# A change to a kernel

A Trainium2 kernel in raw Bass. Each change is traced through the code before it is run; then its result is given, and at the end why.

## The inputs

From the reference program:

~~~python
D_MODEL = 2048
BATCH = 1
SEQ = 256
DEPTH = 2
CHUNK = 64
N_META = 16
N_MIXERS = 2
N_S5_LAYERS = (DEPTH + 1) // 2
N_ATT_LAYERS = DEPTH // 2
EPS = 1e-6
S5_WIDTH = D_MODEL // 2
S5_GROUP = 16
S5_GROUPS = S5_WIDTH // S5_GROUP
S5_STATE = 64
DT_MIN = 1e-3
DT_MAX = 1e-1
HEAD_DIM = 64
N_HEADS = D_MODEL // HEAD_DIM
N_KV = N_HEADS // 8
GQA = N_HEADS // N_KV
Q_WIDTH = N_HEADS * HEAD_DIM
KV_WIDTH = N_KV * HEAD_DIM
WINDOW = 128
WINDOW_CHUNKS = WINDOW // CHUNK
REL_BUCKETS = 32
REL_MAX_DIST = 128
D_FF = 4 * D_MODEL
kernel_name = "hybrid_s5_swa_sink_streaming_trunk"
~~~

The reference program's inputs, by name, type and shape:

~~~text
x: float32 [1, 256, 2048]
meta_tokens: float32 [16, 2048]
norm_mix_gain: float32 [2, 2048]
norm_mlp_gain: float32 [2, 2048]
s5_w_in: float32 [1, 2048, 1024]
s5_log_dt: float32 [1, 64]
s5_a_re: float32 [1, 64, 64]
s5_a_im: float32 [1, 64, 64]
s5_b_re: float32 [1, 64, 64, 16]
s5_b_im: float32 [1, 64, 64, 16]
s5_c_re: float32 [1, 64, 16, 64]
s5_c_im: float32 [1, 64, 16, 64]
s5_d: float32 [1, 1024]
s5_w_glu: float32 [1, 1024, 1024]
s5_b_glu: float32 [1, 1024]
s5_w_out: float32 [1, 1024, 2048]
attn_w_qkv: float32 [1, 2048, 2560]
attn_q_gain: float32 [1, 64]
attn_k_gain: float32 [1, 64]
attn_sinks: float32 [1, 32]
attn_w_o: float32 [1, 2048, 2048]
rel_bias_table: float32 [32, 32]
mlp_w1: float32 [2, 2048, 8192]
mlp_w2: float32 [2, 8192, 2048]
~~~

## The kernel

This version passes the check below. Parts that the changes do not touch are left out, as marked.

~~~python
import math
from contextlib import ExitStack
import numpy as np
import concourse.bass as bass
from concourse import mybir
F32, F32R, I32 = mybir.dt.float32, mybir.dt.float32r, mybir.dt.int32
ACT, ALU, AX = mybir.ActivationFunctionType, mybir.AluOpType, mybir.AxisListType
D, NMETA, SEQ = 2048, 16, 256
L = NMETA + SEQ
KT = D // 128
EPS = 1e-6
WIDTH, GROUPS, GCH, STATE = D // 2, 64, 16, 64
CT = WIDTH // 128
PAIRS = GROUPS // 2
# ... lines 15 to 41 left out
V_GAIN, V_D, V_BGLU, V_QG, V_KG, NVEC = 0, 64, 72, 80, 81, 82
# ... lines 43 to 64 left out
def trunk(nc, x, meta, g_mix, g_mlp, w_in, log_dt, a_re, a_im, b_re, b_im, c_re, c_im, d_skip,
# ... lines 66 to 69 left out
    def sem(name):
        if name not in sems:
            sems[name] = ctx.enter_context(nc.semaphore(name))
        return sems[name]
    def sb(name, shape, dt=F32):
        return ctx.enter_context(nc.sbuf_tensor(name, shape, dt))
    def at(offset, name, shape, dt=F32):
        with ExitStack() as st:
            if offset:
                st.enter_context(nc.sbuf_tensor(f"below_{name}", [128, offset // 4], F32))
            return st.enter_context(nc.sbuf_tensor(name, shape, dt))
# ... lines 81 to 88 left out
    def view(ap, dims):
        return bass.AP(ap.tensor, ap.offset, [list(ap.ap[0])] + [list(d) for d in dims])
    with ctx:
        h = sb("h", [128, KT, L])
        raw = sb("raw", [128, RING, 2, 512])
        cst = sb("cst", [128, 6, 128])
        vecs = sb("vecs", [128, NVEC])
        hbglu = sb("hbglu", [128, 8])
        sinkb = sb("sinkb", [128, NH])
        var = sb("var", [128, L])
# ... lines 99 to 104 stand in the diff
        steps, mask8, mask16 = cst[:, 5, 0:25], cst[:, 5, 32:40], cst[:, 5, 40:56]
        HG, A0, AR, WS = 0, 34816, 52224, 139264
        whi = at(WS, "whi", [128, RING, 2, 512], F32R)
        wlo = at(WS + 16384, "wlo", [128, RING, 2, 512], F32R)
        hg_hi = at(HG, "hg_hi", [128, KT, L], F32R)
        hg_lo = at(HG + 17408, "hg_lo", [128, KT, L], F32R)
        a_hi = at(A0, "a_hi", [128, CT, L], F32R)
        a_lo = at(A0 + 8704, "a_lo", [128, CT, L], F32R)
        rbuf = at(AR, "rbuf", [128, 4, L])
        asq = at(AR + 4352, "asq", [128, 4, L])
        sqb = at(AR + 8704, "sqb", [128, 4, L])
        ssq = at(AR + 13056, "ssq", [128, 4, L])
        hg = at(HG, "hg", [128, KT, L])
        wb = at(HG + 17408, "wb", [128, CT, 2, 2, 128])
        gt = at(HG + 17408, "gt", [128, CT, 2, L], F32R)
        g_hi, g_lo = gt[:, :, 0, :], gt[:, :, 1, :]
# ... lines 121 to 126 stand in the diff
        braw = at(AR + 16384, "braw", [PAIRS, 2, 2 * STATE * GCH])
        bp = at(AR + 16384, "bp", [128, 2, 2, PAIRS * 32])
# ... lines 129 to 133 left out
        btmp = at(AR + 32768, "btmp", [128, 2, PAIRS, GCH])
        z = [at(A0 + 13056, "z0", [128, 2, 4 * CHUNKS]), at(AR + 37120, "z1", [128, 2, 4 * CHUNKS])]
        dssq = at(AR + 37120, "dssq", [128, 3, 128])
        biast = at(AR + 38656, "biast", [NH, NREL])
        oh = at(AR + 40000, "oh", [32, NREL])
        tbl = at(AR + 41344, "tbl", [32, NH])
        decay = [at(AR + 41472 + 2176 * k, f"decay{k}", [128, 4 * CHUNKS]) for k in range(2)]
# ... lines 141 to 159 stand in the diff
        bias_m = at(AR + 34816, "bias_m", [128, 2, NH, NMETA])
        qn = at(AR + 38912, "qn", [128, 4, SEQ])
        kk = at(AR + 43008, "kk", [128, NKV, 2, KEYS - 128 + CHUNK + SEQ])
        pnw = at(AR + 53760, "pnw", [128, HEADS, 128])
        pnm = at(AR + 57856, "pnm", [128, HEADS, NMETA])
# ... lines 165 to 169 left out
        vpad = at(AR + 67648, "vpad", [128, 2, NMETA + CHUNK + SEQ])
# ... lines 171 to 190 left out
        def load_half(sp, h0, i, src):
            if h0 >= RING:
                sp.wait_ge(sem("lo_split"), half(h0 - RING + 1, i))
            else:
                sp.wait_ge(sem("in_used"), N_IN - RING + h0 + 1)
            sp.dma_start(raw[:, h0 % RING, :, :], src).then_inc(s_raw[h0 % RING], 16)
        def split_hi(act, h0, i=None):
            k = h0 % RING
            n = 16 * ((N_IN + h0) // RING + 1)
            act.wait_ge(s_raw[k], n if i is None else n + 16 * (32 // RING) * i)
            if h0 >= RING:
                act.wait_ge(sem("half_used"), half(h0 - RING + 1, i))
            nc.scalar.activation(whi[:, k, :, :], raw[:, k, :, :], ACT.Copy).then_inc(sem("hi_split"), 1)
        def split_lo(dve, h0, i=None):
            k = h0 % RING
            dve.wait_ge(sem("hi_split"), half(h0 + 1, i))
            nc.vector.tensor_tensor(wlo[:, k, :, :], raw[:, k, :, :], whi[:, k, :, :],
                                    ALU.subtract).then_inc(sem("lo_split"), 1)
        def mm_half(pe, h0, i, bset, xh, xl, kt, cols, first, last, packed=False):
# ... lines 210 to 220 left out
        ALLT, REAL = slice(0, L), slice(NMETA, L)
        def mm_group(pe, h0, i, g0, gi, xh, xl, halves, cols, ready=None):
# ... lines 223 to 228 left out
        def norm_act(act, k, g, cols, written):
            act.wait_ge(*written)
            for t in range(4 * g, 4 * g + 4):
                last = nc.scalar.activation(gained[k][0][:, t, cols], h[:, t, cols], ACT.Copy,
                                            scale=vecs[:, V_GAIN + 16 * k + t:V_GAIN + 16 * k + t + 1])
# ... lines 234 to 236 left out
            nc.scalar.activation(sqb[:, :, cols], h[:, 4 * g:4 * g + 4, cols],
                                 ACT.Square).then_inc(sem("sq_ready"), 1)
# ... lines 239 to 249 left out
        def norm_pe(pe, k, bank, cols):
# ... lines 251 to 254 left out
            m.then_inc(sem("stat_ready"), 1)
        chain = [0]
        def link(ins):
            chain[0] += 1
            ins.then_inc(sem("dve_chain"), 1)
            nc.vector.wait_ge(sem("dve_chain"), chain[0])
        def newton(y, v, t):
            link(nc.vector.scalar_tensor_tensor(out=t, in0=v, scalar=-0.5, in1=y, op0=ALU.mult, op1=ALU.mult))
            link(nc.vector.tensor_tensor(t, t, y, ALU.mult))
            link(nc.vector.scalar_tensor_tensor(out=y, in0=t, scalar=1.5, in1=y, op0=ALU.add, op1=ALU.mult))
        def norm_var_dve(dve, k, cols):
            n = cols.stop - cols.start
            dve.wait_ge(sem("stat_ready"), k + 1)
# ... lines 268 to 283 stand in the diff
            h0, g0 = H + 32 * c, G + 6 * c
            atok = slice(0, cols.stop - cols.start)
            k = 1 + 2 * layer
            for g in range(2):
                def ready(j):
                    if c == 0 and g == 0 and j % 2 == 0:
                        pe.wait_ge(sem("hg_ready"), 4 * (k - 1) + j // 2 + 1)
                    if c == 0 and g == 0 and j == 6:
# ... lines 292 to 298 stand in the diff
                    if g == 0 and j % 2 == 0:
                        pe.wait_ge(sem("a_ready"), 16 * layer + 2 * c + j // 2 + 1)
                mm_group(pe, h0 + 16 + 4 * g, None, g0 + 2 + g, None, a_hi, a_lo, 4, atok, ready)
        def mm_wide(pe, h0, bset, kt, first, last):
            pe.wait_ge(sem("lo_split"), h0 + 1)
            k = h0 % RING
            for n in range(4):
                for t in range(2):
                    cols = slice(128 * n, 128 * n + 128)
# ... lines 308 to 312 left out
        def mlp1_pe(pe, c):
            h0, g0 = H_MLP1 + 32 * c, G_MLP1 + 6 * c
            for g in range(2):
                def ready(j):
                    if c == 0 and g == 0 and j % 2 == 0:
                        pe.wait_ge(sem("hg_ready"), 8 + j // 2 + 1)
                    if c == 0 and g == 0 and j == 6:
# ... lines 320 to 326 stand in the diff
                    mm_wide(pe, h0 + 8 * g + j, (g0 + g) % 2, 2 * j, j == 0, j == 7)
            for kk_, (g, j) in enumerate(W2_ORDER):
# ... lines 329 to 331 left out
                if j == 0 and c == 0:
                    for tb in range(2):
                        for t in range(4):
                            nc.tensor.matmul(acc[:, bank + tb, 128 * t:128 * t + 128],
                                             h[:, 4 * g + t, NMETA + 128 * tb:NMETA + 128 * tb + 128], ident,
# ... lines 337 to 397 left out
        def bias_load(eng, k):
# ... lines 399 to 403 left out
            else:
                pr, par = (k - 2) // 2, k % 2
                first = REL0 - NMETA - CHUNK * (2 * pr + par + 1) + 1
                eng.dma_start(bias_m[64 * par:64 * par + 64, pr, :, :],
                              bass.AP(bd.tensor, first, [[1, 64], [NREL, NH], [1, NMETA]])).then_inc(sem("bias_landed"), 16)
        def mlp_act(act, H, G, layer, c, i, cols, last_chunk):
            h0, g0 = (H + 32 * c, G + 6 * c) if i is None else (H, G)
            n = cols.stop - cols.start
            for j in range(32):
# ... lines 413 to 417 left out
                if layer == 0 and c == 0 and i is None and j in BIAS_AFTER:
                    if j == BIAS_AFTER[0]:
                        act.wait_ge(sem("bias_stored"), 16)
                        act.wait_ge(sem("g_ready"), CT)
                    bias_load(act, BIAS_AFTER.index(j))
                if ends in (0, 1):
                    cnt = 16 * layer + ends + (2 * c if i is None else 2 * i)
                    if layer:
# ... lines 426 to 428 left out
                        nc.scalar.activation(rbuf[:, :, 0:n], acc[:, low:low + 4, n:2 * n],
                                             ACT.Copy).then_inc(sem("low_part"), 1)
# ... lines 431 to 433 left out
                    nc.scalar.activation(asq[:, :, 0:n], rbuf[:, :, 0:n], ACT.Square).then_inc(sem("a_sq_ready"), 1)
                    act.wait_ge(sem("a_sq_ready"), cnt + 1)
                    nc.scalar.activation(a_hi[:, 4 * ends:4 * ends + 4, 0:n], asq[:, :, 0:n],
                                         ACT.Copy).then_inc(sem("a_hi_ready"), 1)
                if last_chunk and ends is not None and ends >= 2 and layer == 0:
                    norm_act(act, 2, ends - 2, ALLT, (sem("group_out"), g0 + ends + 1))
# ... lines 440 to 448 left out
        def _(sp):
            sp.dma_start(prow[:, 0, :], a_re[0].rearrange("(q g) p -> q (g p)", g=2)).then_inc(sem("par_landed"), 16)
            sp.dma_start(prow[:, 1, :], a_im[0].rearrange("(q g) p -> q (g p)", g=2)).then_inc(sem("par_landed"), 16)
            sp.dma_start(dtrow[:, :], log_dt[0].rearrange("(q g) -> q g", g=2)).then_inc(sem("par_landed"), 16)
            def x_block(b):
                for tb in range(2):
                    sp.dma_start(xs[:, tb, 512 * b:512 * b + 512],
                                 x[0, 128 * tb:128 * tb + 128, 512 * b:512 * b + 512]).then_inc(sem(f"x_landed{b}"), 16)
            def in_weights(k):
                g, j = k // 4, k % 4
                if k >= RING:
# ... lines 460 to 477 stand in the diff
                for g in range(n_groups):
                    for j in range(halves):
                        src = w[256 * j:256 * j + 256, col0 + 512 * g:col0 + 512 * g + 512]
                        load_half(sp, h0 + halves * g + j, None, src.rearrange("(t p) n -> p t n", p=128))
            def stream_mlp(H, layer):
                with sp.Fori(0, 8) as c:
                    for g in range(2):
                        for j in range(8):
                            src = w1[layer, 256 * j:256 * j + 256, bass.ds(c * 1024 + 512 * g, 512)]
                            load_half(sp, H + 8 * g + j, c, src.rearrange("(t p) n -> p t n", p=128))
# ... lines 488 to 493 left out
            stream(H_QKV, w_qkv[0], 1, 8, D)
            stream(H_QKV + 8, w_qkv[0], 4, 8)
            for k, (g, j) in enumerate(WO_ORDER):
                src = w_o[0, 256 * j:256 * j + 256, 512 * g:512 * g + 512]
                load_half(sp, H_WO + k, None, src.rearrange("(t p) n -> p t n", p=128))
            stream_mlp(H_MLP1, 1)
            for g in range(4):
                sp.wait_ge(sem("group_out"), G_MLP1 + 44 + g + 1)
                sp.dma_start(out[0].rearrange("(b p) n -> p b n", p=128)[:, :, 512 * g:512 * g + 512],
                             out_rows[:, :, 512 * g:512 * g + 512]).then_inc(sem("out_landed"), 16)
            sp.wait_ge(sem("out_landed"), 4 * 16)
# ... lines 505 to 510 stand in the diff
                m = tr(acc[:, 6, PAIRS * k:PAIRS * (k + 1)], prow[:, k, :], ident[0:PAIRS, 0:PAIRS])
            m.then_inc(sem("par_tr"), 1)
            pe.wait_ge(sem("gain_landed"), 16)
            tr(acc[:, 7, 0:KT], vrow[0:KT, :], ident[0:KT, 0:KT]).then_inc(sem("gain_tr"), 1)
            def x_unit(n):
                if n == 0:
                    pe.wait_ge(sem("ms_landed"), 16)
                if n % 2 == 0:
                    pe.wait_ge(sem(f"x_landed{n // 2}"), 32)
                if n >= 2:
                    pe.wait_ge(sem("x_out"), n - 1)
                for t in range(2):
                    k, bank = 2 * n + t, 2 + 2 * (n % 2) + t
                    tr(acc[:, bank, 0:NMETA], ms[:, 128 * k:128 * k + 128], ident[0:NMETA, 0:NMETA])
                    for tb in range(2):
                        m = tr(acc[:, bank, NMETA + 128 * tb:NMETA + 128 * tb + 128],
                               xs[:, tb, 128 * k:128 * k + 128], ident)
                m.then_inc(sem("x_tr"), 1)
            def b_turn(part):
                pe.wait_ge(sem("b_landed"), 32)
                pe.wait_ge(*((sem("par_out"), 1), (sem("gain_out"), 1))[part])
# ... lines 532 to 535 left out
            def c_turn(part):
                pe.wait_ge(sem(f"c_landed{part}"), 16 * 8)
# ... lines 538 to 542 left out
            def in_half(g, j):
                k = 4 * g + j
                if g == 0:
                    pe.wait_ge(sem("hg0_ready"), 2 * j + 2)
                if g == 1 and j == 0:
                    pe.wait_ge(sem("bc_ready"), 1)
                if g == 2 and j == 0:
                    pe.wait_ge(sem("kd_ready"), 1)
                if g == 3 and j == 0:
                    pe.wait_ge(sem("u_out"), 3)
                pe.wait_ge(s_raw[k % RING], 16 * (k // RING + 1))
                for n in range(2):
                    for t in range(4):
# ... lines 556 to 566 stand in the diff
            x_unit(6)
            x_unit(7)
# ... lines 569 to 594 stand in the diff
                pe.wait_ge(sem("bp_ready"), k // 2 + 1)
                for i in range(CT):
                    m = tr(acc[:, 2 + 2 * (k % 2) + i // 4, 128 * (i % 4):128 * (i % 4) + 128],
                           bp[:, k // 2, k % 2, 128 * i:128 * i + 128], ident)
# ... lines 599 to 601 left out
            in_half(1, 1)
            wb_turn(2)
            wb_turn(3)
            in_half(1, 2)
# ... lines 606 to 634 left out
            def s5_out(i):
# ... lines 636 to 647 left out
                pe.wait_ge(*((sem("zc_ready"), i + 1) if i < CT - 1 else (sem("zc_last"), 1)))
# ... lines 649 to 656 left out
            def glu_part(j, n0):
                pe.wait_ge(sem("g_ready"), 2 * j + 2)
                pe.wait_ge(sem("lo_split"), H_GLU + j + 1)
                if j == 0:
                    pe.wait_ge(*((sem("v_read"), CT) if n0 else (sem("u_out"), 4)))
                k = (H_GLU + j) % RING
                for n in range(n0, n0 + 2):
                    for t in range(2):
                        for p, (w, xx) in enumerate(((whi, g_hi), (whi, g_lo), (wlo, g_hi))):
                            m = nc.tensor.matmul(acc[:, n, 0:L], w[:, k, t, 128 * n:128 * n + 128], xx[:, 2 * j + t, :],
                                                 start=j == 0 and t == 0 and p == 0, stop=j == 3 and t == 1 and p == 2)
                if n0:
                    m.then_inc(sem("half_used"), 1)
            s5_in(0)
            responses()
# ... lines 672 to 678 stand in the diff
                for g, j in beside[i]:
                    in_half(g, j)
                if i >= 5:
                    glu_part(i - 5, 0)
# ... lines 683 to 693 stand in the diff
                def ready(j):
                    if g == 0 and j % 2 == 0:
                        pe.wait_ge(sem("z_ready"), j // 2 + 1)
                mm_group(pe, H_OUT + 4 * g, None, G_OUT + g, None, a_hi, a_lo, 4, ALLT, ready)
            for c in range(8):
                mlp_pe(pe, H_MLP0, G_MLP0, 0, c, ALLT)
# ... lines 700 to 739 left out
            def turn_probs(s):
# ... lines 741 to 748 left out
                tr(acc[:, 6, 128:256], pnm[:, :, :].rearrange("p a b -> p (a b)"),
                   ident).then_inc(sem("t_ready"), 1)
# ... lines 751 to 767 left out
            def attend(n, j):
# ... lines 769 to 778 left out
                    turn_probs(2 * n + 1)
                if j == 7 and n == NKV - 1:
# ... lines 781 to 787 stand in the diff
                    pe.wait_ge(sem("group_out"), G_QKV + g)
                if g == 2:
                    pe.wait_ge(sem("kv_read"), 1)
                def ready(j):
                    if g == 0 and j % 2 == 0:
                        pe.wait_ge(sem("hg_ready"), 4 + j // 2 + 1)
                    if g == 0 and j == 6:
                        pe.wait_ge(sem("group_out"), G_QKV)
                        norm_pe(pe, 2, STAT_BANK[2], ALLT)
# ... lines 797 to 807 left out
            for k, (g, j) in enumerate(WO_ORDER):
# ... lines 809 to 817 left out
                mm_half(pe, H_WO + k, None, WO_BANK[g], o_hi, o_lo, 2 * j, slice(0, SEQ), j == 0, j == 7, True)
# ... lines 819 to 821 left out
                mlp1_pe(pe, c)
        @block.scalar
# ... lines 824 to 832 stand in the diff
                b = 2 + 2 * (n % 2)
                for t in range(2):
                    op = nc.scalar.activation(hg[:, 2 * n + t, :], acc[:, b + t, 0:L], ACT.Copy,
                                              scale=vecs[:, 2 * n + t:2 * n + t + 1])
                op.then_inc(sem("hg0_ready"), 1)
                nc.scalar.activation(h[:, 2 * n:2 * n + 2, :], acc[:, b:b + 2, 0:L], ACT.Copy).then_inc(sem("x_out"), 1)
            def turns(src, dst_half, dst_full, ready, done):
                act.wait_ge(sem(ready), 1)
                nc.scalar.activation(dst_full, src, ACT.Sin, scale=SIN_FULL)
                nc.scalar.activation(dst_half, src, ACT.Sin, scale=SIN_FULL / 2).then_inc(sem(done), 1)
            def spread(dst, src, ready, n, done):
                act.wait_ge(sem(ready), n)
                for g in range(2):
                    ps = slice(64 * g, 64 * g + 64)
                    op = nc.scalar.activation(dst[ps, :, :].rearrange("p k (q g c) -> p k q g c", g=2, c=GCH)[:, :, :, g, :],
                                              src[ps, :, :, :], ACT.Copy)
                op.then_inc(sem(done), 1)
# ... lines 850 to 878 stand in the diff
                    act.wait_ge(sem("scan_ready"), i - 1)
                for a in range(4):
                    op = nc.scalar.activation(decay[i % 2][:, CHUNKS * a + 1:CHUNKS * (a + 1)], view(ones[:, 0:1], [[0, CHUNKS - 1]]), ACT.Copy,
                                              scale=prm[:, MAGT, 4 * i + a:4 * i + a + 1])
                op.then_inc(sem("decay_ready"), 1)
            def chunk_angles(k):
# ... lines 885 to 887 left out
                nc.scalar.activation(sinb[:, q, :], cosb[:, q, :], ACT.Sin, scale=SIN_FULL, bias=phase[:, 0:1])
                nc.scalar.activation(cosb[:, q, :], cosb[:, q, :], ACT.Abs, bias=phase[:, 1:2]).then_inc(sem("angle_abs"), 1)
                act.wait_ge(sem("angle_abs"), k + 1)
                nc.scalar.activation(cosb[:, q, :], cosb[:, q, :], ACT.Sin, scale=SIN_FULL,
                                     bias=phase[:, 2:3]).then_inc(sem("cos_ready"), 1)
            def wb_out(k):
                act.wait_ge(sem("wb_tr"), k + 1)
                b = 2 + 2 * (k % 2)
                nc.scalar.activation(wb[:, :, k // 2, k % 2, :],
                                     acc[:, b:b + 2, :].rearrange("p b (t n) -> p (b t) n", t=4),
# ... lines 898 to 903 stand in the diff
                                                  acc[:, 0:2, :].rearrange("p k (i q c) -> p k i q c", i=CT, c=GCH)[:, :, :, q, :],
                                                  ACT.Copy, scale=mask8[:, 2 * q + g:2 * q + g + 1])
# ... lines 906 to 916 left out
            for power in range(2):
# ... lines 918 to 925 stand in the diff
                nc.scalar.activation(thb[:, :, :], tb[:, :, :], ACT.Tanh, scale=math.sqrt(2 / math.pi)).then_inc(sem("th_ready"), 1)
# ... lines 927 to 933 stand in the diff
            for j in range(8):
                split_hi(act, H_GLU + j + RING)
                if j % 4 == 3:
# ... lines 937 to 940 left out
                    for n in range(4):
                        last = nc.scalar.activation(rbuf[:, n, :], acc[:, 4 * ((G_GLU + g) % 2) + n, 0:L], ACT.Tanh,
                                                    scale=0.5, bias=hbglu[:, 4 * g + n:4 * g + n + 1])
                    last.then_inc(sem("glu_tanh"), 1)
                    act.wait_ge(sem("group_out"), G_GLU + g + 1)
                    nc.scalar.activation(a_hi[:, 4 * g:4 * g + 4, :], rbuf[:, :, :], ACT.Copy,
                                         scale=0.5).then_inc(sem("z_hi_ready"), 1)
            for j in range(16):
                split_hi(act, H_OUT + j + RING)
                if j % 4 == 3:
                    norm_act(act, 1, j // 4, ALLT, (sem("group_out"), G_OUT + j // 4 + 1))
# ... lines 952 to 955 left out
            def inverse_root(v, y, ready, n, done):
# ... lines 957 to 959 left out
                nc.scalar.activation(y, y, ACT.Exp, scale=-0.5).then_inc(sem(done), 1)
            def q_squares(n):
                act.wait_ge(sem("group_out"), G_QKV + 2 + n)
                nc.scalar.activation(qsq[:, :, :], qn[:, :, :], ACT.Square).then_inc(sem("qsq_ready"), 1)
            def exps(s):
# ... lines 965 to 970 left out
                for hh in range(HEADS):
                    nc.scalar.activation(e[:, hh, :], p[:, hh, :], ACT.Exp, bias=small[:, b + 1, hh:hh + 1],
                                         accum_out=small[:, b + 3, hh:hh + 1])
                nc.scalar.activation(small[:, b + 4, :], small[:, b + 2, :], ACT.Exp).then_inc(sem("exp_ready"), 1)
            def turned(s):
# ... lines 976 to 978 left out
                nc.scalar.activation(ptm[:, :].rearrange("p (c q) -> p c q", q=CHUNK)[:, :, ::-1],
                                     acc[:, 6, 128:256].rearrange("p (c q) -> p c q", q=CHUNK),
                                     ACT.Copy).then_inc(sem("pt_ready"), 1)
            def out_rows(s):
                n, pr = s // 2, s % 2
                act.wait_ge(sem("o_made"), s + 1)
                nc.scalar.activation(o_sb[:, 4 * n:4 * n + 4, 128 * pr:128 * pr + 128],
                                     acc[:, 7, :].rearrange("p (t q) -> p t q", t=4), ACT.Copy).then_inc(sem("o_out"), 1)
            def out_hi(n):
# ... lines 988 to 990 left out
                nc.scalar.activation(o_hi[:, 4 * n:4 * n + 4, :], o_sb[:, 4 * n:4 * n + 4, :],
                                     ACT.Copy).then_inc(sem("o_hi_ready"), 1)
# ... lines 993 to 1003 left out
            for j in range(40):
# ... lines 1005 to 1012 left out
                if j == 7:
                    act.wait_ge(sem("group_out"), G_QKV + 1)
                    nc.scalar.activation(ksq[:, :, :], kvb[:, 0:2, :], ACT.Square).then_inc(sem("ksq_ready"), 1)
# ... lines 1016 to 1038 left out
        def _(pool):
# ... lines 1040 to 1043 left out
                pool.wait_ge(sem("pool_chain"), pchain[0])
            tt = nc.gpsimd.tensor_tensor
# ... lines 1046 to 1051 stand in the diff
                        src = c[0].rearrange("(t q g) c p -> t g q c p", t=4, g=2)[t, g]
                        pool.dma_start(craw[:, part, t, 64 * g:64 * g + 64], src).then_inc(sem(f"c_landed{part}"), 16)
# ... lines 1054 to 1060 left out
            pool.dma_start(sinkb[:, :], bass.AP(sinks.tensor, sinks.offset, [[0, 128], [1, NH]])).then_inc(sem("sink_landed"), 16)
# ... lines 1062 to 1070 left out
            pool.wait_ge(sem("cst_landed"), 16)
# ... lines 1072 to 1076 left out
            for i in range(CT - 1):
# ... lines 1078 to 1082 left out
                tt(zc[i % 2][:, :, :], z[i % 2][:, :, :], twice(cosb, i),
                   ALU.mult).then_inc(sem("zc_ready"), 1)
            pool.wait_ge(sem("g_ready"), CT)
# ... lines 1086 to 1092 left out
            for s in range(8):
# ... lines 1094 to 1099 left out
                tt(pnm[:, :, :], e_sb[s % 2][:, :, 128:KEYS], view(rd, [[1, HEADS], [0, NMETA]]),
                   ALU.mult).then_inc(sem("p_ready"), 1)
        @block.vector
# ... lines 1103 to 1108 stand in the diff
            dve.wait_ge(sem("par_landed"), 48)
            v.tensor_copy(prow[:, 2, :].rearrange("q (g p) -> q g p", g=2),
                          view(dtrow[:, :], [[1, 2], [0, STATE]])).then_inc(sem("dt_spread"), 1)
            dve.wait_ge(sem("par_tr"), 1)
            v.tensor_copy(prm[:, 0:3, :], acc[:, 6, 0:3 * PAIRS]).then_inc(sem("par_out"), 1)
            dve.wait_ge(sem("par_out"), 1)
            def exp_exact(dst, src):
                x_, k_, r_, q_ = P(T0), P(T1), P(T2), P(T3)
                link(ts(x_, src, -87.0, 88.0, ALU.max, ALU.min))
                link(ts(k_, x_, 1.4426950408889634, MAGIC, ALU.mult, ALU.add))
                link(ts(k_, k_, MAGIC, None, ALU.subtract))
# ... lines 1120 to 1144 left out
            def params_2():
                x_, k_, r_, q_, ki = P(T0), P(T1), P(T2), P(T3), P(T4).bitcast(I32)
                two, whole = P(AR2), P(AI2)
# ... lines 1148 to 1154 stand in the diff
                e = step(ts(k_, x_, 1.4426950408889634, MAGIC, ALU.mult, ALU.add))
                after(a)
                a = step(ts(whole, two, MAGIC, MAGIC, ALU.add, ALU.subtract))
                after(e)
                e = step(ts(k_, k_, MAGIC, None, ALU.subtract))
# ... lines 1160 to 1189 left out
                a = step(stt(out=angs[:, :, :], in0=angs[:, :, :], scalar=0.0, in1=angs[:, :, :],
# ... lines 1191 to 1193 left out
                step(ts(ki, k_, 127.0, None, ALU.add))
                after(e)
                e = step(stt(out=q_, in0=q_, scalar=1.0, in1=r_, op0=ALU.add, op1=ALU.mult))
# ... lines 1197 to 1202 stand in the diff
                tt(P(T1), P(T1), P(T2), ALU.add)
                dve.wait_ge(sem("turn_sines"), 1)
                link(tt(P(T0), P(SH), P(SH), ALU.mult))
                link(stt(out=P(T0), in0=P(T0), scalar=-2.0, in1=one, op0=ALU.mult, op1=ALU.add))
                tt(P(BRE), P(MAG), P(T0), ALU.mult)
                link(tt(P(BIM), P(MAG), P(SN), ALU.mult))
                v.reciprocal(P(T1), P(T1))
                link(tt(P(T2), P(BRE), one, ALU.subtract))
                tt(P(T3), P(T2), P(ARE), ALU.mult)
                link(tt(P(T4), P(BIM), P(AIM), ALU.mult))
# ... lines 1213 to 1227 left out
            def scale(dst, src, swapped, re, im, sign, done):
                f_re = view(P(re), [[0, 2], [1, PAIRS], [0, GCH]])
                f_im = view(P(im - 1), [[PAIRS, 2], [1, PAIRS], [0, GCH]]) if sign < 0 \
                    else view(P(im), [[-PAIRS, 2], [1, PAIRS], [0, GCH]])
                tt(dst[:, :, :, :], src, f_re, ALU.mult)
                link(tt(btmp[:, :, :, :], swapped, f_im, ALU.mult))
                tt(dst[:, :, :, :], dst[:, :, :, :], btmp[:, :, :, :], ALU.add).then_inc(sem(done), 1)
            def angle_sums(k):
                q = ANGLE_PART[k]
                n = q.stop - q.start
                tt(cosb[:, q, :].rearrange("p q (a b) -> p q a b", b=8),
                   view(angs[:, q, :], [[25, n], [1, 17], [0, 8]]),
                   view(angs[:, q, 17:18], [[25, n], [0, 17], [1, 8]]), ALU.add).then_inc(sem("angle_sum"), 1)
            def angle_wrap(k):
                dve.wait_ge(sem("angle_sum"), k + 1)
                flat = cosb[:, ANGLE_PART[k], :].rearrange("p q j -> p (q j)")
                stt(out=flat, in0=flat, scalar=1.0, in1=flat, op0=ALU.is_ge, op1=ALU.subtract).then_inc(sem("angle_ready"), 1)
            def u_out(g):
                dve.wait_ge(sem("in_used"), 4 * g + 4)
# ... lines 1247 to 1252 stand in the diff
            params_2()
            dve.wait_ge(sem("b_tr"), 2)
            scale(bc[0], acc[:, 6:8, :].rearrange("p k (c q) -> p k q c", c=GCH),
                  view(acc[:, 7, :], [[-512, 2], [1, PAIRS], [PAIRS, GCH]]), FRE, FIM, -1, "bc_ready")
# ... lines 1257 to 1277 stand in the diff
                     in1=vecs[:, V_KG:V_KG + 1], op0=ALU.mult, op1=ALU.mult))
            dve.wait_ge(sem("cos_ready"), 1)
            def rotate_in(i):
# ... lines 1281 to 1288 left out
                if i >= 2:
                    dve.wait_ge(sem("zc_ready"), i - 1)
# ... lines 1291 to 1302 left out
            def rotate_out(i):
# ... lines 1304 to 1313 left out
                if i == CT - 1:
                    tt(zc[i % 2][:, :, :], zz[:, :, :], twice(cosb, i),
                       ALU.mult).then_inc(sem("zc_last"), 1)
# ... lines 1317 to 1327 left out
            for s in range(CT + 2):
                if s == 2:
                    dve.wait_ge(sem("cos_ready"), 2)
                if s < CT:
# ... lines 1332 to 1334 left out
                if s >= 2:
                    s5_gelu(s - 2)
# ... lines 1337 to 1342 stand in the diff
                if s < CT:
# ... lines 1344 to 1353 stand in the diff
                    g = j // 4
                    if g:
                        dve.wait_ge(sem("z_ready"), 1)
                    dve.wait_ge(sem("g_ready"), CT)
# ... lines 1358 to 1389 left out
            def softmax_max(s):
# ... lines 1391 to 1399 left out
                tt(p[:, :, 128:KEYS], acc[:, 6, 0:128].rearrange("p (h k) -> p h k", k=NMETA),
                   view(root, [[1, HEADS], [0, NMETA]]), ALU.mult).then_inc(sem("s_read"), 1)
# ... lines 1402 to 1437 left out
            for j in range(40):
# ... lines 1439 to 1441 left out
                if j % 8 == 7:
# ... lines 1443 to 1453 left out
                    else:
                        if g > 1:
                            dve.wait_ge(sem("s_ready"), 2 * g - 2)
                        tt(qn[:, :, :].rearrange("p t (c q) -> p (t c) q", q=CHUNK)[:, :, ::-1],
                           acc[:, 0:2, :].rearrange("p b (c q) -> p (b c) q", q=CHUNK),
                           view(rstd[:, REAL], [[0, 4], [1, SEQ]]), ALU.mult).then_inc(sem("group_out"), 1)
# ... lines 1460 to 1462 left out
                if j == 9:
                    dve.wait_ge(sem("kv_stat"), 1)
                    ts(kv_[:, :, :], acc[:, 4:6, 0:L], EPS, None, ALU.add).then_inc(sem("kv_mean"), 1)
# ... lines 1466 to 1505 left out
def kernel(**inputs):
# ... lines 1507 to 1509 left out
    consts, onehot = shape_constants()
# ... lines 1511 to 1519 left out
~~~

## The check

Each version is built for the chip and then run in the instruction-level simulator with its race detector on. The run must end, and the outputs must be finite and agree with the reference within bounds. A version can fail by a data race, a semaphore race, a deadlock, NaN or inf, wrong values, a read of memory that it has not written, or a refusal by the build. The simulator fills memory that was never written with NaN and refuses most reads of bytes that still belong to an earlier tile. The race detector takes semaphore waits and drains, with what follows from them, as order. Queue order serves between TensorE's matmuls and transposes, except in the row-tile case below; on another engine it does not order a compute instruction's write after an earlier compute instruction's read, whatever the distance. It also counts as data races, when nothing orders them, two engines on one PSUM bank and 32-partition quadrant, reads included; two matmuls from different row tiles of one tiling mode into one bank and quadrant; and two Pool instructions in which different Q7 cores both read or both write the same 16 partitions, the cores being counted from each operand's start partition. A wait on an engine's compute instruction covers its earlier compute instructions. Most reads of SBUF or PSUM bytes last written under another tensor's name are refused, padding included.

## Change 1, to the kernel above

~~~diff
--- before.py
+++ after.py
@@ -99,6 +99,8 @@
         rs0 = sb("rs0", [128, L])
         rstd = sb("rstd", [128, L])
         phase = sb("phase", [128, 4])
+        ssqc = sb("ssqc", [128, 6])
+        roots = sb("roots", [128, 4, 3])
         acc = ctx.enter_context(nc.psum_tensor("acc", [128, 8, 512], F32))
         ident, ones, block64 = cst[:, 0, :], cst[:, 1, :], cst[:, 2, :]
         mask2, mask32 = cst[:, 3, :], cst[:, 4, :]
@@ -121,6 +123,7 @@
         u = at(A0, "u", [128, CT, L])
         rot = at(A0 + 8704, "rot", [128, 2, 4 * CHUNKS])
         angs = at(A0 + 8704, "angs", [128, PAIRS, 25])
+        ms2 = at(A0 + 11904, "ms2", [128, D // 8])
         angr = at(AR + 61568, "angr", [128, PAIRS, 25])
         ca = at(AR, "ca", [128, 2, 2, CT, 128])
         craw = at(AR, "craw", [128, 2, 4, 128])
@@ -141,19 +144,18 @@
         prow = at(AR + 41472, "prow", [PAIRS, 3, 128])
         dtrow = at(AR + 43008, "dtrow", [PAIRS, 2])
         kd = at(AR + 45824, "kd", [128, 2, CT, 128])
+        warm = at(AR + 45824, "warm", [128, 128])
         prm = at(AR + 54016, "prm", [128, 27, PAIRS])
         cc = at(AR + 57472, "cc", [128, 2, PAIRS, GCH])
         cw = [at(AR + 61568 + 4096 * k, f"cw{k}", [128, 2, PAIRS, GCH]) for k in range(2)]
         bc = [at(AR + 73856 + 4096 * k, f"bc{k}", [128, 2, PAIRS, GCH]) for k in range(2)]
         dg = at(AR + 82048, "dg", [128, CT, 64])
         eye = at(AR + 84096, "eye", [128, 64])
-        ssqc = at(AR + 84352, "ssqc", [128, 4])
         vrow = at(AR + 84368, "vrow", [NVEC, 128])
         cosb = at(WS - 2048, "cosb", [128, PAIRS, CHUNKS])
         sinb = at(WS - 2048 + 17408, "sinb", [128, PAIRS, CHUNKS])
-        xs = at(WS - 2048, "xs", [128, 2, D])
-        ms = at(WS - 2048 + 16384, "ms", [NMETA, D])
-        ms2 = at(WS - 2048 + 24576, "ms2", [128, D // 8])
+        xs = at(HG + 17408, "xs", [128, 2, D])
+        ms = at(A0, "ms", [NMETA, D])
         s_sb = [at(AR + 4608 * k, f"s_sb{k}", [128, HEADS, KEYS]) for k in range(2)]
         e_sb = [at(AR + 9216 + 4608 * k, f"e_sb{k}", [128, HEADS, KEYS]) for k in range(2)]
         bias_w = at(AR + 18432, "bias_w", [128, NH, 128])
@@ -268,16 +270,16 @@
             nc.vector.tensor_scalar(var[:, cols], acc[:, STAT_BANK[k], 0:n], 1.0 / D, EPS, ALU.mult,
                                     ALU.add).then_inc(sem("var_ready"), 1)
         def norm_root_dve(dve, k, cols):
-            dve.wait_ge(sem("rs0_ready"), k + 1)
+            dve.wait_ge(sem("rs0_ready"), k)
             link(nc.vector.tensor_copy(rstd[:, cols], rs0[:, cols]))
             newton(rstd[:, cols], var[:, cols], rs0[:, cols])
         def norm_rstd_dve(dve, k, cols):
             norm_var_dve(dve, k, cols)
             norm_root_dve(dve, k, cols)
         def norm_rstd_act(act, k, cols):
-            act.wait_ge(sem("var_ready"), k + 1)
+            act.wait_ge(sem("var_ready"), k)
             nc.scalar.activation(rs0[:, cols], var[:, cols], ACT.Ln).then_inc(sem("ln_ready"), 1)
-            act.wait_ge(sem("ln_ready"), k + 1)
+            act.wait_ge(sem("ln_ready"), k)
             nc.scalar.activation(rs0[:, cols], rs0[:, cols], ACT.Exp, scale=-0.5).then_inc(sem("rs0_ready"), 1)
         STAT_BANK = [4, 4 * ((G_MLP0 + 1) % 2), 4 * ((G_QKV + 1) % 2), 4 * ((G_MLP1 + 1) % 2)]
         def mlp_pe(pe, H, G, layer, c, cols):
@@ -292,7 +294,7 @@
                         pe.wait_ge(sem("group_out"), g0)
                         norm_pe(pe, k, STAT_BANK[k], cols)
                 if c == 0 and g == 1:
-                    pe.wait_ge(sem("var_ready"), k + 1)
+                    pe.wait_ge(sem("var_ready"), k)
                 mm_group(pe, h0 + 8 * g, None, g0 + g, None, *gained[k], 8, cols, ready)
             for g in range(4):
                 def ready(j):
@@ -320,7 +322,7 @@
                         pe.wait_ge(sem("group_out"), g0)
                         norm_pe(pe, 3, STAT_BANK[3], REAL)
                 if c == 0 and g == 1:
-                    pe.wait_ge(sem("var_ready"), 4)
+                    pe.wait_ge(sem("var_ready"), 3)
                 pe.wait_ge(sem("group_out"), g0 + (2 * g - 2 if c else g - 1))
                 for j in range(8):
                     ready(j)
@@ -460,18 +462,18 @@
                     sp.wait_ge(sem("in_used"), k - RING + 1)
                 src = w_in[0][512 * j:512 * j + 512, 256 * g:256 * g + 256]
                 sp.dma_start(raw_in(k % RING), src.rearrange("(t p) n -> p t n", p=128)).then_inc(s_raw[k % RING], 16)
+            sp.dma_start(ms[:, :], meta).then_inc(sem("ms_landed"), 16)
             x_block(0)
-            sp.dma_start(ms[:, :], meta).then_inc(sem("ms_landed"), 16)
             x_block(1)
             for part, b in enumerate((b_re, b_im)):
                 sp.dma_start(braw[:, part, :], b[0].rearrange("(q g) p c -> q (g p c)", g=2)).then_inc(sem("b_landed"), 16)
             in_weights(0)
+            sp.dma_start(ms2[:, :], bass.AP(meta.tensor, meta.offset,
+                                            [[D // 8, 8], [D, NMETA], [1, D // 8]])).then_inc(sem("ms2_landed"), 16)
             x_block(2)
             in_weights(1)
             x_block(3)
             in_weights(2)
-            sp.dma_start(ms2[:, :], bass.AP(meta.tensor, meta.offset,
-                                            [[D // 8, 8], [D, NMETA], [1, D // 8]])).then_inc(sem("ms2_landed"), 16)
             for k in range(3, N_IN):
                 in_weights(k)
             def stream(h0, w, n_groups, halves, col0=0):
@@ -505,6 +507,11 @@
         @block.tensor
         def _(pe):
             tr = nc.tensor.transpose
+            def warm_up(n):
+                for _ in range(n):
+                    nc.tensor.matmul(acc[:, 0, 0:128], warm[:, :], warm[:, :], start=True, stop=True)
+            pe.wait_ge(sem("warm_ready"), 1)
+            warm_up(4)
             pe.wait_ge(sem("ident_landed"), 16)
             pe.wait_ge(sem("dt_spread"), 1)
             for k in range(3):
@@ -556,11 +563,12 @@
                         m = nc.tensor.matmul(acc[:, IN_BANK[g] + n, 0:L], raw_in(k % RING)[:, t, 128 * n:128 * n + 128],
                                              hg[:, 4 * j + t, :], start=j == 0 and t == 0, stop=j == 3 and t == 3)
                 m.then_inc(sem("in_used"), 1)
+            warm_up(6)
             for n in range(4):
                 x_unit(n)
+            in_half(0, 0)
             b_turn(0)
             b_turn(1)
-            in_half(0, 0)
             x_unit(4)
             x_unit(5)
             in_half(0, 1)
@@ -569,26 +577,31 @@
             in_half(0, 2)
             c_turn(0)
             c_turn(1)
+            pe.wait_ge(sem("ssqc_ready"), 1)
+            pe.wait_ge(sem("steps_landed"), 16)
+            nc.tensor.matmul(acc[0:NMETA, 2, 0:2], mask16, ssqc[:, 4:6], start=True,
+                             stop=True).then_inc(sem("meta_ssq"), 1)
             in_half(0, 3)
             pe.wait_ge(sem("vec_landed"), 16 * 9)
             tr(acc[:, 3, 0:NVEC], vrow[:, :], ident[0:NVEC, 0:NVEC]).then_inc(sem("start_tr"), 1)
             pe.wait_ge(sem("bias_in_landed"), 32)
+            pe.wait_ge(sem("sums_made"), 1)
             nc.tensor.matmul(acc[0:NH, 2, 0:NREL], tbl[:, :], oh[:, :], start=True,
                              stop=True).then_inc(sem("start_tr"), 1)
+            in_half(1, 0)
             pe.wait_ge(sem("cst_landed"), 16)
             pe.wait_ge(sem("dssq_ready"), 1)
             pe.wait_ge(sem("cc_out"), 1)
             for tb in range(2):
                 nc.tensor.matmul(acc[:, 4, NMETA + 128 * tb:NMETA + 128 * tb + 128], ones, dssq[:, tb, :],
                                  start=True, stop=True, skip_group_check=True)
-            nc.tensor.matmul(acc[:, 4, 0:NMETA], ones, dssq[:, 2, 0:NMETA], start=True, stop=True,
+            nc.tensor.matmul(acc[:, 4, 0:NMETA], ones[0:NMETA, :], dssq[0:NMETA, 2, 0:NMETA], start=True, stop=True,
                              skip_group_check=True).then_inc(sem("stat_ready"), 1)
-            in_half(1, 0)
             def wb_turn(k):
                 if k == 0:
                     pe.wait_ge(sem("start_out"), 2)
                 if k == 1:
-                    pe.wait_ge(sem("var_ready"), 1)
+                    pe.wait_ge(sem("rstd_out"), 1)
                     pe.wait_ge(sem("cc_out"), 2)
                 if k >= 2:
                     pe.wait_ge(sem("wb_ready"), k - 1)
@@ -672,7 +685,7 @@
             s5_in(1)
             in_half(1, 3)
             in_half(2, 0)
-            beside = {1: [(2, 1), (2, 2)], 2: [(2, 3)], 3: [(3, 0), (3, 1)], 4: [(3, 2), (3, 3)], 5: [], 6: []}
+            beside = {1: [(2, 1)], 2: [(2, 2), (2, 3)], 3: [(3, 0), (3, 1)], 4: [(3, 2), (3, 3)], 5: [], 6: []}
             for i in range(1, CT - 1):
                 s5_in(i + 1)
                 s5_out(i - 1)
@@ -683,11 +696,10 @@
             s5_out(CT - 2)
             for j in range(2):
                 glu_part(j, 2)
-            glu_part(2, 0)
-            glu_part(2, 2)
             s5_out(CT - 1)
-            for n in range(2):
-                glu_part(3, 2 * n)
+            for j in (2, 3):
+                glu_part(j, 0)
+                glu_part(j, 2)
             pe.wait_ge(sem("g_ready"), CT)
             mm_group(pe, H_GLU + 4, None, G_GLU + 1, None, g_hi, g_lo, 4, ALLT)
             for g in range(4):
@@ -781,7 +793,7 @@
                     values(2 * n + 1)
             for g in range(5):
                 if g == 1:
-                    pe.wait_ge(sem("var_ready"), 3)
+                    pe.wait_ge(sem("var_ready"), 2)
                 if g >= 3:
                     values(2 * (g - 3) + 1)
                 if g >= 1:
@@ -824,9 +836,10 @@
         def _(act):
             act.dma_start(cst[:, 0, :], consts[:, 0:128]).then_inc(sem("ident_landed"), 16)
             act.dma_start(vrow[0:KT, :], g_mix[0].rearrange("(a b) -> a b", b=128)).then_inc(sem("gain_landed"), 16)
-            act.dma_start(cst[:, 1:6, :], consts[:, 128:768].rearrange("p (a b) -> p a b", a=5)).then_inc(sem("cst_landed"), 16)
+            act.dma_start(cst[:, 5, 0:56], consts[:, 640:696]).then_inc(sem("steps_landed"), 16)
             act.wait_ge(sem("gain_tr"), 1)
             nc.scalar.activation(vecs[:, 0:KT], acc[:, 7, 0:KT], ACT.Copy).then_inc(sem("gain_out"), 1)
+            act.dma_start(cst[:, 1:5, :], consts[:, 128:640].rearrange("p (a b) -> p a b", a=4)).then_inc(sem("cst_landed"), 16)
             act.wait_ge(sem("gain_out"), 1)
             def x_unit(n):
                 act.wait_ge(sem("x_tr"), n + 1)
@@ -850,29 +863,36 @@
             for n in range(3):
                 x_unit(n)
             turns(P(F1), P(SH), P(SN), "turn_ready", "turn_sines")
-            for n in range(3, 8):
+            def squares(part):
+                act.wait_ge(sem("sums_zero"), 1)
+                for b in range(2):
+                    cols = slice(1024 * part, 1024 * part + 1024)
+                    op = nc.scalar.activation(xs[:, b, cols], xs[:, b, cols], ACT.Square,
+                                              accum_out=ssqc[:, 2 * part + b:2 * part + b + 1])
+                return op
+            x_unit(3)
+            squares(0)
+            act.wait_ge(sem("ms2_landed"), 16)
+            nc.scalar.activation(ms2[:, :], ms2[:, :], ACT.Square, accum_out=ssqc[:, 4:5])
+            for n in range(4, 8):
                 x_unit(n)
-            for b in range(2):
-                nc.scalar.activation(xs[:, b, :], xs[:, b, :], ACT.Square, accum_out=ssqc[:, b:b + 1])
+            squares(1).then_inc(sem("ssqc_ready"), 1)
             for part in range(2):
                 act.wait_ge(sem("c_tr"), part + 1)
                 nc.scalar.activation(cc[:, part, :, :], acc[:, 4 + part, :].rearrange("p (q c) -> p q c", c=GCH),
                                      ACT.Copy, scale=(1.0, -1.0)[part]).then_inc(sem("cc_out"), 1)
-            act.wait_ge(sem("ms2_landed"), 16)
-            nc.scalar.activation(ms2[:, :], ms2[:, :], ACT.Square,
-                                 accum_out=ssqc[:, 2:3]).then_inc(sem("ssqc_ready"), 1)
-            act.wait_ge(sem("ssqc_ready"), 1)
-            act.wait_ge(sem("cst_landed"), 16)
-            for b in range(2):
-                nc.scalar.activation(dssq[:, b, :], ident, ACT.Copy, scale=ssqc[:, b:b + 1])
-            nc.scalar.activation(dssq[:, 2, 0:NMETA], mask16, ACT.Copy, scale=ssqc[:, 2:3]).then_inc(sem("dssq_ready"), 1)
             act.wait_ge(sem("bp_zero"), 1)
             spread(bp[:, 0, :, :], bc[0], "bc_ready", 1, "bp_ready")
-            norm_rstd_act(act, 0, ALLT)
             act.wait_ge(sem("bp_zero"), 2)
             spread(bp[:, 1, :, :], bc[1], "bc_ready", 2, "bp_ready")
+            act.wait_ge(sem("roots_ready"), 1)
+            for b in range(2):
+                nc.scalar.activation(dssq[:, b, :], ident, ACT.Copy, scale=roots[:, 1, b:b + 1])
+            nc.scalar.activation(dssq[0:NMETA, 2, 0:NMETA], ident[0:NMETA, 0:NMETA], ACT.Copy,
+                                 scale=roots[0:NMETA, 1, 2:3]).then_inc(sem("dssq_ready"), 1)
             def decays(i):
                 if i == 0:
+                    act.wait_ge(sem("cst_landed"), 16)
                     act.wait_ge(sem("decay_zero"), 1)
                     act.wait_ge(sem("square_ready"), 1)
                 if i >= 2:
@@ -898,6 +918,7 @@
                                      ACT.Copy).then_inc(sem("wb_ready"), 1)
             def responses_out():
                 act.wait_ge(sem("kd_tr"), 1)
+                act.wait_ge(sem("steps_landed"), 16)
                 for g in range(2):
                     for q in range(4):
                         op = nc.scalar.activation(kd[:, :, :, 32 * q + 16 * g:32 * q + 16 * g + 16],
@@ -918,8 +939,11 @@
                 spread(ca[:, power, :, :, :].rearrange("p k i n -> p k (i n)"), cw[power], "cw_ready", power + 1, "ca_ready")
             responses_out()
             chunk_angles(1)
-            SPLIT_AT = {2: 0, 4: 1, 6: 2, 7: 3}
+            SPLIT_AT = {2: 0, 4: 1, 6: 2}
             for i in range(CT):
+                if i == CT - 1:
+                    act.wait_ge(sem("zc_last"), 1)
+                    split_hi(act, 3)
                 act.wait_ge(sem("y_ready"), i + 1)
                 nc.scalar.activation(tb[:, :, :], y_of(i), ACT.Square, scale=math.sqrt(0.044715)).then_inc(sem("ysq_ready"), 1)
                 act.wait_ge(sem("t_made"), i + 1)
@@ -927,7 +951,7 @@
                 if i + 2 < CT:
                     decays(i + 2)
                 if i in SPLIT_AT:
-                    act.wait_ge(*((sem("zc_ready"), i + 1) if i < CT - 1 else (sem("zc_last"), 1)))
+                    act.wait_ge(sem("zc_ready"), i + 1)
                     split_hi(act, SPLIT_AT[i])
                 act.wait_ge(sem("gh_ready"), i + 1)
                 nc.scalar.activation(view(g_hi[:, i, :], BY_CHUNK), ghb[:, :, :], ACT.Copy, scale=0.5).then_inc(sem("g_hi_ready"), 1)
@@ -1046,6 +1070,7 @@
             rows = [(V_GAIN + 16 * k, (g_mix, g_mlp)[k % 2][k // 2].rearrange("(a b) -> a b", b=128)) for k in (1, 2, 3)]
             rows += [(V_D, d_skip[0].rearrange("(a b) -> a b", b=128)),
                      (V_BGLU, b_glu[0].rearrange("(a b) -> a b", b=128))]
+            pool.wait_ge(sem("x_landed0"), 32)
             for part, c in enumerate((c_re, c_im)):
                 for t in range(4):
                     for g in range(2):
@@ -1103,6 +1128,9 @@
         def _(dve):
             v = nc.vector
             tt, ts, stt = v.tensor_tensor, v.tensor_scalar, v.scalar_tensor_tensor
+            v.memset(warm[:, :], 0.0).then_inc(sem("warm_ready"), 1)
+            v.memset(roots[:, :, :], 1.0)
+            v.memset(ssqc[:, :], 0.0).then_inc(sem("sums_zero"), 1)
             for k, turn in enumerate((SIN_FULL / 2, 0.5, -SIN_FULL / 4)):
                 op = v.memset(phase[:, k:k + 1], turn)
             op.then_inc(sem("phase_ready"), 1)
@@ -1148,7 +1176,7 @@
                 wide = [[1, PAIRS], [0, 25]]
                 n_ = view(steps, [[0, PAIRS], [1, 25]])
                 dve.wait_ge(sem("turn_ready"), 1)
-                dve.wait_ge(sem("cst_landed"), 16)
+                dve.wait_ge(sem("steps_landed"), 16)
                 e = step(ts(x_, P(LRE), -87.0, 88.0, ALU.max, ALU.min))
                 a = step(ts(two, P(F1), 2.0, None, ALU.mult))
                 after(e)
@@ -1197,6 +1225,7 @@
                 after(e)
                 link(ts(ki, ki, 23, None, ALU.logical_shift_left))
                 link(stt(out=P(MAG), in0=q_, scalar=1.0, in1=P(T4), op0=ALU.add, op1=ALU.mult))
+                dve.wait_ge(sem("cst_landed"), 16)
                 one = ones[:, 0:PAIRS]
                 tt(P(T1), P(ARE), P(ARE), ALU.mult)
                 link(tt(P(T2), P(AIM), P(AIM), ALU.mult))
@@ -1247,6 +1276,19 @@
                 b = (0, 6, 0, 0)[g]
                 tt(u[:, 2 * g:2 * g + 2, :], acc[:, b:b + 2, 0:L], view(rstd[:, :], [[0, 2], [1, L]]),
                    ALU.mult).then_inc(sem("u_out"), 1)
+            def token_roots():
+                y, vr, t = roots[:, 1, :], roots[:, 2, :], roots[:, 3, :]
+                dve.wait_ge(sem("ssqc_ready"), 1)
+                tt(roots[:, 0, 0:2], ssqc[:, 0:2], ssqc[:, 2:4], ALU.add)
+                dve.wait_ge(sem("meta_ssq"), 1)
+                v.tensor_copy(roots[0:NMETA, 0, 2:3], acc[0:NMETA, 2, 0:1]).then_inc(sem("sums_made"), 1)
+                dve.wait_ge(sem("sums_made"), 1)
+                link(ts(vr, roots[:, 0, :], 1.0 / D, EPS, ALU.mult, ALU.add))
+                link(ts(t.bitcast(I32), vr.bitcast(I32), 1, None, ALU.logical_shift_right))
+                link(ts(y.bitcast(I32), t.bitcast(I32), -1.0, float(0x5F3759DF), ALU.mult, ALU.add))
+                for _ in range(3):
+                    newton(y, vr, t)
+                ts(y, y, 1.0, None, ALU.mult).then_inc(sem("roots_ready"), 1)
             def both(t):
                 return t[:, :, :, :], t[:, ::-1, :, :]
             params_1()
@@ -1257,21 +1299,21 @@
             dve.wait_ge(sem("bc_ready"), 1)
             scale(bc[1], *both(bc[0]), BRE, BIM, -1, "bc_ready")
             params_3()
+            angle_sums(0)
+            angle_wrap(0)
+            token_roots()
             dve.wait_ge(sem("start_tr"), 1)
             v.tensor_copy(vecs[:, KT:], acc[:, 3, KT:NVEC]).then_inc(sem("start_out"), 1)
+            dve.wait_ge(sem("cc_out"), 2)
+            scale(cw[0], *both(cc), BRE, BIM, 1, "cw_ready")
             dve.wait_ge(sem("start_tr"), 2)
             v.tensor_copy(biast[:, :], acc[0:NH, 2, 0:NREL]).then_inc(sem("start_out"), 1)
-            dve.wait_ge(sem("ssqc_ready"), 1)
-            angle_sums(0)
-            angle_wrap(0)
-            norm_var_dve(dve, 0, ALLT)
-            dve.wait_ge(sem("cc_out"), 2)
-            scale(cw[0], *both(cc), BRE, BIM, 1, "cw_ready")
-            norm_root_dve(dve, 0, ALLT)
+            dve.wait_ge(sem("stat_ready"), 1)
+            v.tensor_copy(rstd[:, :], acc[:, 4, 0:L]).then_inc(sem("rstd_out"), 1)
+            dve.wait_ge(sem("rstd_out"), 1)
             u_out(0)
             dve.wait_ge(sem("cw_ready"), 1)
             scale(cw[1], *both(cc), AR2, AI2, 1, "cw_ready")
-            angle_sums(1)
             dve.wait_ge(sem("start_out"), 2)
             ts(hbglu[:, :], vecs[:, V_BGLU:V_BGLU + 8], 0.5, None, ALU.mult)
             link(stt(out=vecs[:, V_KG:V_KG + 1], in0=vecs[:, V_QG:V_QG + 1], scalar=HD ** -0.5,
@@ -1337,6 +1379,7 @@
                 if s < CT:
                     scan(s)
                 if s == 0:
+                    angle_sums(1)
                     angle_wrap(1)
                 if s >= 2:
                     s5_low(s - 2)
@@ -1344,10 +1387,10 @@
                     rotate_out(s)
                 if s in (4, 6, 8):
                     split_lo(dve, s // 2 - 2)
+                if s == CT:
+                    split_lo(dve, 3)
                 if 1 <= s <= CT:
                     s5_cubic(s - 1)
-                if s == CT + 1:
-                    split_lo(dve, 3)
             for j in range(8):
                 split_lo(dve, H_GLU + j + RING)
                 if j % 4 == 3:
~~~

### Trace

1. The hunks in order.
 - `ssqc` [128,6] and `roots` [128,4,3] get storage of their own. `ms2` moves to A0+11904, `ms` to A0, `xs` to HG+17408. `warm` is placed at AR+45824.
 - `rs0_ready`, `var_ready` and `ln_ready` waits drop by one.
 - SP: `ms` goes first and `ms2` earlier.
 - PE: warm-up matmuls into bank 0, `in_half(0, 0)` before `b_turn`, a `meta_ssq` matmul into bank 2, a `sums_made` wait, a K=16 stat matmul, `in_half(1, 0)` moved, `wb_turn(1)` on `rstd_out`, (2,2) moved, GLU order changed.
 - ACT: `cst` load split under `steps_landed`/`cst_landed`, squares in two parts, `dssq` from `roots`, first hi split 3 earlier.
 - Pool waits for `x_landed0`.
 - DVE: three memsets, `token_roots`, `rstd` copied from bank 4, `angle_sums(1)` moved into the loop, `split_lo(dve, 3)` moved to s == 8.

2. New places in bytes. `xs` is 2*2048*4 = 16384, so 17408..33792. `hg` ends at 17408 and A0 is 34816. `wb` shares that range. ACT writes `wb` after `wb_tr`. `wb_turn(0)` waits for `start_out` 2, which follows `token_roots` and `ssqc_ready`, so the squares on `xs` are covered. `ms` is 8192 bytes at A0, under `u`; `u_out(0)` waits for `in_used` 4, which covers the PE reads. `angs` is 32*25*4 = 3200 bytes, A0+8704..11904, and `ms2` starts exactly there and ends at A0+12928. Clear of each other.

3. Are the in-place squares ordered after the transposes? `squares(0)` covers columns 0..1023, read by PE units 0..3 (k up to 7). ACT's `x_unit(3)` waits for `x_tr` 4. `squares(1)` follows `x_unit(7)`, hence `x_tr` 8. The `sums_zero` wait also covers the `roots` memset before it. Closed by these waits.

4. Bank 2: `x_unit(6)` is copied from banks 2 and 3 by ACT. PE waits `ssqc_ready` before `meta_ssq`, and that increment is on an ACT instruction after `x_unit(6)` and `x_unit(7)`, so the copies are done. The bias matmul then overwrites bank 2 after `sums_made`, the DVE read. Bank 4: the stat matmuls wait for `cc_out` 1, and `wb_turn(1)` waits for `rstd_out` 1. Bank 0: the warm-ups and `in_half(0, …)` are all TensorE, whose PSUM writes land in issue order by the Trainium skill's PSUM page.

5. Values. Partition 16*part+token of `ms2` matched with `mask16` gives token t on partition t. Columns 0:2 plus 2:4 of `ssqc` are the two halves. Column 5 is zero by memset. In `token_roots` the integer seed passes through fp32, which the Trainium skill calls exact only below 2^24. The rounding is relative to about 1e9, so the seed moves by tens of units in the last place; three Newton rounds take 3.4% to well below fp32. Partitions above 15 of column 2 hold 1.0. `ones` times a diagonal of roots broadcasts rstd. Correct.

6. Row tiles: the stat matmul with `ones[0:NMETA, :]` has K=16 after two K=128 ones in bank 4. The check names different row tiles of one tiling mode; a 16-row operand at partition 0 and a full 128-row one are not two row positions of one mode. No conflict follows.

7. Semaphore renumbering: `stat_ready` still gets its first increment, from the K=16 matmul, so k = 1 waits for 2. `var_ready` now counts 1, 2, 3 for k = 1, 2, 3. The printed waits use k, 3 and 2. They agree.

8. Constants: `steps` in `params_2`, `mask8` in `responses_out` and `mask16` on PE each wait for `steps_landed`. `ones` in `params_2` waits for `cst_landed`; `decays(0)` also. `ident` on ACT follows `gain_tr`, which PE issues after `ident_landed`.

9. Deadlock question. DVE in `token_roots` waits for `meta_ssq`; PE reaches it after `c_turn(1)` and `ssqc_ready`; ACT issues the squares before `cc_out`. ACT waits for `roots_ready` after both spreads, and DVE produced `bc_ready` 2 before `token_roots`. PE waits for `dssq_ready` after `start_tr` 2, which needs only `sums_made`. No cycle. In the late part, ACT at i = 7 waits for `zc_last`, made by `rotate_out(7)` at s = 7; `split_lo(dve, 3)` at s = 8 waits for `hi_split` 4, which ACT issues before `y_ready` 8. In PE, (2,3) stays at i = 2, so `in_used` 12 arrives at the same point. No cycle there either.

10. `angle_sums(1)`: before, it stood after `scale(cw[1], …)`, ahead of the loop. Now it runs at s == 0 after `scan(s)`. Its source is `view(angs[:, q, :], …)`, at A0+8704..11904. `rot = at(A0 + 8704, "rot", [128, 2, 4 * CHUNKS])` has the same start, 2*544*4 = 4352 bytes, A0+8704..13056, so it covers all of `angs`. Is `rot` written before the moved read?

11. At s = 0 `scan(0)` must follow `rotate_in(0)`, which supplies its input. A complex rotation by cosine and sine needs a product buffer besides `z`, and `rot` has the shape of one `z`. The printed `if i >= 2: dve.wait_ge(sem("zc_ready"), i - 1)` stands some lines into the `rotate_in` section, consistent with a first product going elsewhere before `z[i % 2]` is reused. The body of `rotate_in` is left out, so the line that writes `rot` is not seen. `zc`, `z` and `zz` are the names in the printed part of `rotate_out`; `rot` is not among them.

12. In the old order every printed read of `angs` came before the loop, and only the wrap, which touches `cosb` alone, was inside it. If `rotate_in(0)` writes `rot`, `angle_sums(1)` reads bytes last written under another tensor's name, on every schedule, since both are in DVE program order. The check refuses such a read before any value could be compared.

13. `angle_sums(0)` runs before the loop, and its `cosb` at WS-2048 no longer shares bytes with `xs`. `vrow` ends at AR+84880, below AR+84992. The remaining moved work is sound as traced.

14. Ranking: the semaphores, banks and values close by their lines. The one place with no closing line is `angle_sums(1)` reading `angs` after `rotate_in(0)` on the overlapping `rot`. The forecast is a refused read of another tile's data, with the reservation that the write to `rot` is in unseen lines.

Verdict before the run: it reads memory that it has not written, or goes out of bounds (chance of passing: 32 in 100).

### Result

The version read memory that it had not written, or went out of bounds.

~~~text
RuntimeError: Attempt to read data for sbuf tensor angs (id: 47) accessed memory that's potentially conflicting with
  - rot (line 80, 
~~~

## Trying a fix

Steps 10 to 12 found it: `angs`, id 47, is read by `angle_sums(1)` after `rot` took its bytes. Line 80 belongs to the `rot` entry, where the message is cut. The read must return before `rotate_in(0)`; the original place, before a `link`, also orders the later overwrite.

~~~diff
--- before.py
+++ after.py
@@ -1315,4 +1315,5 @@
             dve.wait_ge(sem("cw_ready"), 1)
             scale(cw[1], *both(cc), AR2, AI2, 1, "cw_ready")
+            angle_sums(1)
             dve.wait_ge(sem("start_out"), 2)
             ts(hbglu[:, :], vecs[:, V_BGLU:V_BGLU + 8], 0.5, None, ALU.mult)
@@ -1380,5 +1381,4 @@
                     scan(s)
                 if s == 0:
-                    angle_sums(1)
                     angle_wrap(1)
                 if s >= 2:
~~~

Both reads of `angs` now precede the loop, and the `link` on `V_KG` waits behind the second, so a later write to `rot` is ordered. `angle_sum` still reaches 2 before `angle_wrap(1)`, and `cosb` no longer shares bytes with `xs`. No storage is added. The remaining risk is a fault hidden behind this refusal, in the renumbered waits or the late weight splits, whose neighbours are partly left out. Chance of passing: 87 in 100.

The patched version passed the check.

The pass confirms that `angs` is read before `rot` takes its bytes; the patched version was not run on a chip. The patch cures the fault and gives up the part of the change that moved `angle_sums(1)` to `if s == 0:`. "The read must return before `rotate_in(0)`" is too strong: storage for `angs` outside `rot` would also serve. That `rotate_in(0)` writes `rot` is a guess at left-out lines. The `link` was not tested alone.

## Why change 1 failed

The check's own rule decides: most reads of SBUF or PSUM bytes last written under another tensor's name are refused, and this read was one of them. Before the change, `angle_sums(1)` stood ahead of the loop, and the `link` on `V_KG` behind it made DVE wait for that read. Queue order alone would not order the later overwrite after the read.

A chip has no such name check; by the code's layout it would take whatever `rot` holds as angles and compute wrong sines and cosines for the second part (not run).

The trace in hindsight. Steps 10 to 12 decided it, and the result bears them out. One detail of step 11 is false: it lists `z` among the names in the printed part of `rotate_out`, which shows `zc`, `zz` and `cosb`; `z` stands in the Pool part. Step 9 is too narrow where it says that `start_tr` 2 "needs only `sums_made`": the printed lines before that matmul also wait for `vec_landed` and `bias_in_landed`. The verdict rests on neither. Step 11 also rested on left-out lines: it inferred the write of `rot` from its shape and from the need for a product buffer. The result settles that `rot` held those bytes at the read; which instruction wrote them stays likely. The patched version's pass bears out, within the simulator, the closings of steps 2 to 9 and 13, since it keeps the rest of the change and returns only `angle_sums(1)` to its earlier place.

To carry over. When a read of a hand-placed buffer is moved later, compare its byte range with every buffer at overlapping offsets that is now written between the writes which supply that read and the read itself. Here `angs` and `rot` had the same start.
